# A change to a kernel

A Trainium2 kernel in Tile. Each change is traced through the code before it is run; then its result is given, and at the end why.

## The inputs

From the reference program:

~~~python
D_MODEL = 1024
BATCH = 1
SEQ = 512
DEPTH = 1
DEC_BATCH = 1
DEC_SEQ = 32
PAST_LEN = 256
CHUNK = 64
N_META = 16
D_FF = 2816
D_CONV = 1024
CONV_WIDTH = 3
N_HEADS = 16
QK_NOPE = 64
QK_ROPE = 32
QK_DIM = QK_NOPE + QK_ROPE
V_HEAD = 64
Q_LORA = 384
KV_LORA = 128
ROPE_THETA = 10000.0
RMS_EPS = 1e-6
Q_BLOCK = 128
NEG_INF = -1e30
COL_SIZES = (D_CONV, D_CONV, D_CONV, Q_LORA, KV_LORA, QK_ROPE, D_MODEL, D_MODEL)
D_IN_ALL = sum(COL_SIZES)
kernel_name = "hybrid_shortconv_mla_macaron_stream_step"
_drawn_inputs = setup_inputs
def setup_inputs(seed: int = 0) -> dict:
    key = jax.random.key(seed)
    ks = jax.random.split(key, 32)
    f32 = jnp.float32
    def nrm(k, shape, scale):
        return jax.random.normal(k, shape, f32) * scale
    def gain(k, dim):
        return 1.0 + 0.02 * jax.random.normal(k, (DEPTH, dim), f32)
    return {
        "x_prompt": nrm(ks[0], (BATCH, SEQ, D_MODEL), 1.0),
        "x_sample": nrm(ks[1], (DEC_BATCH, DEC_SEQ, D_MODEL), 1.0),
        "cache_conv": nrm(ks[2], (DEPTH, DEC_BATCH, CONV_WIDTH - 1, D_CONV), 1.0),
        "cache_kv_latent": nrm(ks[3], (DEPTH, DEC_BATCH, PAST_LEN, KV_LORA), 1.0),
        "cache_k_rope": nrm(ks[4], (DEPTH, DEC_BATCH, PAST_LEN, QK_ROPE), 1.0),
        "meta_tokens": nrm(ks[5], (N_META, D_MODEL), 1.0),
        "ffn1_norm": gain(ks[6], D_MODEL),
        "ffn1_w_gate": nrm(ks[7], (DEPTH, D_MODEL, D_FF), D_MODEL ** -0.5),
        "ffn1_w_up": nrm(ks[8], (DEPTH, D_MODEL, D_FF), D_MODEL ** -0.5),
        "ffn1_w_down": nrm(ks[9], (DEPTH, D_FF, D_MODEL), D_FF ** -0.5),
        "mix_norm": gain(ks[10], D_MODEL),
        "w_in_all": nrm(ks[11], (DEPTH, D_MODEL, D_IN_ALL), D_MODEL ** -0.5),
        "conv_w": nrm(ks[12], (DEPTH, CONV_WIDTH, D_CONV), CONV_WIDTH ** -0.5),
        "w_conv_out": nrm(ks[13], (DEPTH, D_CONV, D_MODEL), D_CONV ** -0.5),
        "q_a_norm": gain(ks[14], Q_LORA),
        "w_uq": nrm(ks[15], (DEPTH, Q_LORA, N_HEADS * QK_DIM), Q_LORA ** -0.5),
        "kv_a_norm": gain(ks[16], KV_LORA),
        "w_ukv": nrm(ks[17], (DEPTH, KV_LORA, N_HEADS * (QK_NOPE + V_HEAD)), KV_LORA ** -0.5),
        "q_norm": gain(ks[18], QK_DIM),
        "k_norm": gain(ks[19], QK_DIM),
        "w_mla_out": nrm(ks[20], (DEPTH, N_HEADS * V_HEAD, D_MODEL), (N_HEADS * V_HEAD) ** -0.5),
        "w_out_all": nrm(ks[21], (DEPTH, D_MODEL, D_MODEL), D_MODEL ** -0.5),
        "ffn2_norm": gain(ks[22], D_MODEL),
        "ffn2_w_gate": nrm(ks[23], (DEPTH, D_MODEL, D_FF), D_MODEL ** -0.5),
        "ffn2_w_up": nrm(ks[24], (DEPTH, D_MODEL, D_FF), D_MODEL ** -0.5),
        "ffn2_w_down": nrm(ks[25], (DEPTH, D_FF, D_MODEL), D_FF ** -0.5),
    }
def setup_inputs(seed=0):
    import zlib
    import numpy as np
    out = dict(_drawn_inputs(seed))
    spreads = {}
    factors = {'ffn1_norm': 4.803,
     'q_a_norm': 8.0,
     'kv_a_norm': 2.746,
     'q_norm': 8.0,
     'k_norm': 8.0,
     'ffn2_norm': 7.95,
     'cache_conv': 3.876}
    for name, (base, spread) in spreads.items():
        noise = np.random.default_rng([zlib.crc32(name.encode()), seed]).standard_normal(out[name].shape)
        drawn = base * np.exp(spread * noise) if base else spread * noise
        out[name] = __import__('jax').numpy.asarray(drawn.astype(out[name].dtype))
    for name, factor in factors.items():
        out[name] = (out[name] * factor).astype(out[name].dtype)
    return out
~~~

## The kernel

This version passes the check below. Parts that the changes do not touch are left out, as marked.

~~~python
from contextlib import ExitStack
from functools import partial
from itertools import chain
import numpy as np
import concourse.bacc as bacc
import concourse.bass as bass
import concourse.tile as tile
from concourse import mybir
from concourse._compat import with_exitstack
from concourse.bass_utils import run_bass_kernel_spmd
from concourse.masks import make_identity
F32 = mybir.dt.float32
F32R = mybir.dt.float32r
I32 = mybir.dt.int32
AF = mybir.ActivationFunctionType
ALU = mybir.AluOpType
AX = mybir.AxisListType
PSUM = bass.MemoryType.PSUM
DRAM = bass.MemoryType.DRAM
P = 128
D = 1024
KD = D // P
META, SAMP, SEQ, PAST = 16, 32, 512, 256
MS = META + SAMP
T = MS + SEQ
L = SAMP + SEQ
FF = 2816
NF = FF // P
HEADS, NOPE, ROPE, QK, VD = 16, 64, 32, 96, 64
HALF = ROPE // 2
QLORA, KVL = 384, 128
KQ = QLORA // P
EPS = 1e-6
CHUNK = 64
NOSYNC = mybir.DependencyInfo(mybir.DependencyClass.NoSync, mybir.DependencyReason.DATA)
NQ = SEQ // P
G = 4
NG = HEADS // G
OB, OC, OV = 0, D, 2 * D
OQ = 3 * D
OKV = OQ + QLORA
OGC = OKV + KVL + ROPE
OGM = OGC + D
KEYS = PAST + SAMP + META + SEQ
KP = PAST + SAMP
QP = 32
QW = QP + SAMP + SEQ
NEG = -1e30
WMAX = KD * P
OUT_ORDER = (0, 4, 1, 5, 2, 6, 3, 7)
class Pieces:
    def __init__(self, engine):
        self.engine = engine
    def __getattr__(self, name):
# ... lines 55 to 57 left out
        def pieces(out, a, b):
            n = out.shape[1]
            step = max(1, 256 // int(np.prod(out.shape[2:])))
            count = -(-n // step)
            cuts = [n * j // count for j in range(count + 1)]
            for lo, hi in zip(cuts, cuts[1:]):
                last = op(out[:, lo:hi], a[:, lo:hi], b[:, lo:hi])
            return last
        return pieces
@with_exitstack
def encoder_step(ctx: ExitStack, tc: tile.TileContext, i, o):
    nc = tc.nc
    V, S, PE, GP = nc.vector, nc.scalar, nc.tensor, Pieces(nc.gpsimd)
    def dma(out, in_):
        return nc.sync.dma_start(out, in_)
    def f(ap):
        return ap.bitcast(F32)
    gp = ctx.enter_context(tc.tile_pool(name="glob", bufs=1))
    wp = ctx.enter_context(tc.tile_pool(name="wts", bufs=3))
    dp = ctx.enter_context(tc.tile_pool(name="spill", bufs=1, space=DRAM))
    ident = gp.tile([P, P], F32, tag="ident", name="ident")
    make_identity(nc, ident)
    ones = gp.tile([P, 1], F32, tag="ones", name="ones")
    GP.memset(ones, 1.0)
    cT = gp.tile([P, 72], F32, tag="cT", name="cT")
    gkv = gp.tile([P, KVL], F32, tag="gkv", name="gkv")
    cs = gp.tile([P, 5, 2, HALF], F32, tag="cs", name="cs")
    xh = gp.tile([P, KD, T], F32R, tag="xh", name="xh")
    xl = gp.tile([P, KD, T], F32R, tag="xl", name="xl")
    r1 = gp.tile([P, 5], F32, tag="r1", name="r1")
    r2 = gp.tile([P, 5], F32, tag="r2", name="r2")
    r3 = gp.tile([P, 5], F32, tag="r3", name="r3")
    gqk = gp.tile([P, 2], F32, tag="gqk", name="gqk")
    y_dram = dp.tile([KD, P, T], F32, tag="y_dram", name="y_dram")
    cy_dram = dp.tile([KD, P, L], F32, tag="cy_dram", name="cy_dram")
    gt_dram = dp.tile([2 * KD, P, L], F32, tag="gt_dram", name="gt_dram")
    cb_dram = dp.tile([KD, P, L], F32, tag="cb_dram", name="cb_dram")
    at_dram = dp.tile([KD, P, L], F32, tag="at_dram", name="at_dram")
    G1, GM, G2, GQA, CW, CC = 0, 8, 16, 24, 27, 51
    def split(hi, lo, src, E=None):
        a = S.copy(hi, src)
        return a, (E or V).tensor_sub(lo, src, f(hi))
    def load(srcs, tiles=None, E=None):
        raw, hi, lo = tiles or (
            wp.tile([P, WMAX], F32, tag="wr", name="wr", bufs=2),
            wp.tile([P, WMAX], F32R, tag="wh", name="wh", bufs=3),
            wp.tile([P, WMAX], F32R, tag="wl", name="wl", bufs=3),
# ... lines 105 to 107 left out
        for src in srcs:
            k, c = src.shape[0] // P, src.shape[1]
            dma(
                raw[:, pos : pos + k * c].rearrange("p (k c) -> p k c", c=c),
                src.rearrange("(k p) c -> p k c", p=P),
            )
# ... lines 114 to 119 left out
            pos += k * c
        split(hi[:, :pos], lo[:, :pos], raw[:, :pos], E)
        return views[0] if len(views) == 1 else views
    def load_early(ws):
        tiles = [
            [wp.tile([P, WMAX], d, tag=t, name=t, bufs=b) for d, t, b in (
# ... lines 126 to 128 left out
        for k0, k1, E in ((0, KD // 2, V), (KD // 2, KD, GP)):
            for w, (raw, hi, lo) in zip(ws, tiles):
                c = slice(k0 * P, k1 * P)
                dma(
                    raw[:, c].rearrange("p (k c) -> p k c", c=P),
                    w[k0 * P : k1 * P].rearrange("(k p) c -> p k c", p=P),
                )
                split(hi[:, c], lo[:, c], raw[:, c], E)
        return [[t.rearrange("p (k c) -> p k c", c=P) for t in ts[1:]] for ts in tiles]
    def mm3(out, a, b, start, stop, onto=False):
        PE.matmul(out, a[0], b[0], start=start, stop=False, skip_group_check=onto)
        PE.matmul(out, a[0], b[1], start=False, stop=False, skip_group_check=onto)
        PE.matmul(out, a[1], b[0], start=False, stop=stop, skip_group_check=onto)
    def at_k(ops, k, cols=slice(None)):
        return ops[0][:, k, cols], ops[1][:, k, cols]
    def rsqrt(pool, out, v, tag):
        sh = list(v.shape)
        a = pool.tile(sh, F32, tag=tag + "a", name=tag + "a")
        b = pool.tile(sh, F32, tag=tag + "b", name=tag + "b")
        V.tensor_scalar(
            out.bitcast(I32), v.bitcast(I32), -0.5, 1597463007.0, op0=ALU.mult, op1=ALU.add
        )
        for _ in range(3):
            V.tensor_mul(a, out, out)
            V.scalar_tensor_tensor(b, a, -0.5, v, op0=ALU.mult, op1=ALU.mult)
            V.scalar_tensor_tensor(out, b, 1.5, out, op0=ALU.add, op1=ALU.mult)
# ... lines 155 to 167 left out
    def halves(ap, lo=0):
        return ap[:, lo:].rearrange("p (h n) -> p h n", n=(T - lo) // 2)
    def summed(pool, gain, lo, y):
        n = (T - lo) // 2
        KH = KD // 2
        xsh = pool.tile([P, KH, 4, n], F32R, tag="xsh", name="xsh")
        xsl = pool.tile([P, KH, 4, n], F32R, tag="xsl", name="xsl")
        def gates():
            return pool.tile([P, 2, 2 * n], F32, tag="tg", name="tg", bufs=3)
        def combine(k, after=None):
            z = gates()
            made = []
            for j in range(2):
                m = k + j * KH
                S.activation(z[:, j], y[:, m, lo:], AF.Identity, scale=cT[:, gain + m : gain + m + 1])
            c = gates().rearrange("p a (b n) -> p (a b) n", n=n)
            b11, b12, b21, b22 = (z[:, j // 2, (j % 2) * n : (j % 2 + 1) * n] for j in range(4))
            made.append(V.tensor_sub(c[:, 0], b11, b12))
# ... lines 186 to 193 left out
            if after:
                for x in made:
                    tc.add_manual_dep(x.ins, after.ins.name, NOSYNC, reason="later")
            return made[-1]
        return gates, (xsh, xsl), [partial(combine, k) for k in range(KH)]
    def ffn(pool, acc, one, wg, wu, wd, lo, y, R, w0, sums, before, done):
        n = (T - lo) // 2
        N2 = 2 * n
        KH = KD // 2
        HW = KH * P
        Rv = halves(R, lo)
        cols = [slice(lo + j * n, lo + (j + 1) * n) for j in range(2)]
        xs = (xh, xl)
        gates, (xsh, xsl), combine = sums
        a = {}
        def pair_tiles(p):
            if p not in a:
                a[p] = [
                    pool.tile([P, 2, N2], F32R, tag=t, name=t, bufs=3) for t in ("ah", "al")
                ]
            return a[p]
        def rows():
            return pool.tile([P, N2], F32, tag="tu", name="tu", bufs=2)
        def two(ap):
            return ap.rearrange("p (h n) -> p h n", n=n)
        def plain(p):
            ah, al = pair_tiles(p)
            w = w0 or [load([x[:, :P]]) for x in (wg, wu)]
            ps = [acc(), acc()]
            order = [(k, q) for k in OUT_ORDER for q in range(2)]
            if w0:
# ... lines 225 to 234 left out
            for x in (wg, wu):
                w = load([x[:, P : 2 * P]])
                ps.append(acc())
                for k in range(KD):
                    for q in range(2):
# ... lines 240 to 254 left out
        def moving(what):
            if what < 4:
                return lambda k: (xsh[:, k, what], xsl[:, k, what])
            k0, q = ((0, 0), (KH, 0), (KH, 1))[what - 4]
            return lambda k: at_k(xs, k0 + k, cols[q])
        X1, X2, X3, X4, B11, B21, B22 = (moving(j) for j in range(7))
        def fetch(w, p):
            c0 = 2 * p * P
            raw = [
                wp.tile([P, WMAX], F32, tag="wr", name="wr", bufs=2),
                pool.tile([P, WMAX], F32, tag="wq", name="wq", bufs=2),
            ]
            for j, t in enumerate(raw):
                c = c0 + (1 - j) * P
                dma(
                    t.rearrange("p (k c) -> p k c", c=P),
                    w[:, c : c + P].rearrange("(k p) c -> p k c", p=P),
                )
            return raw
        made_hi = []
        def operands(raw, after=None):
            def parts(*args):
                views, made = halved(*args)
                steps.extend(made)
                return views
            steps = []
            a11, a12, a21, a22 = (t[:, h * HW : (h + 1) * HW] for t in raw for h in range(2))
            sums = [pool.tile([P, 2 * HW], F32, tag="ws", name="ws", bufs=2) for _ in range(2)]
            s1, s3, s2, s4 = (t[:, h * HW : (h + 1) * HW] for t in sums for h in range(2))
            A = parts(raw[0], wp, "w", 3)
            steps.append(V.tensor_add(s1, a21, a22))
            steps.append(V.tensor_add(s3, a21, a11))
            B = parts(sums[0], pool, "y", 3)
# ... lines 288 to 291 left out
            if after:
                for j, x in enumerate(steps):
                    tc.add_manual_dep(x.ins, after[j > 1].ins.name, NOSYNC, reason="later")
            return views
        def halved(src, where, tag, bufs):
            hi, lo = (
                where.tile(list(src.shape), F32R, tag=tag + t, name=tag + t, bufs=bufs)
                for t in "hl"
            )
            made = split(hi, lo, src)
            return [
                [t[:, h * HW : (h + 1) * HW].rearrange("p (k c) -> p k c", c=P) for t in (hi, lo)]
                for h in range(src.shape[1] // HW)
            ], made
        def product(out, w, x, first=True):
            for k in range(KH):
                mm3(out, at_k(w, k), x(k), first and k == 0, k == KH - 1, not first)
        def kept(src):
            t = pool.tile([P, n], F32, tag="kept", name="kept", bufs=4)
            S.copy(t, src)
            return t
        def job(p, ops, finish, into):
# ... lines 314 to 327 left out
            u3 = pool.tile([P, n], F32, tag="kept", name="kept", bufs=4)
# ... lines 329 to 337 left out
        def plain_job(p, w, finish, into):
            out = into()
            for j in range(2):
                ops = load([w[:, (2 * p + j) * P : (2 * p + j + 1) * P]])
                ps = acc()
                for k in range(KD):
                    for q in range(2):
                        mm3(ps[:, q, :n], at_k(ops, k), at_k(xs, k, cols[q]), k == 0, k == KD - 1)
                S.copy(two(out(j)), ps[:, :, :n])
                yield
            finish()
            yield
        G = {}
        def gate_job(p, ops):
            def into():
                G[p] = gates()
                return lambda j: G[p][:, j]
            def finish():
                g = G[p]
                V.tensor_mul(g, g, R[:, None, lo:].to_broadcast([P, 2, N2]))
                S.activation(g, g, AF.Silu)
            return job(p, ops, finish, into) if ops else plain_job(p, wg, finish, into)
        def up_job(p, ops):
            u = []
            def into():
                u.extend(rows() for _ in range(2))
                return lambda j: u[j]
            def finish():
                ah, al = pair_tiles(p)
                for j in range(2):
                    V.tensor_mul(u[j], u[j], G[p][:, j])
                    split(ah[:, j], al[:, j], u[j], V if p == NF // 2 - 1 else GP)
            return job(p, ops, finish, into)
        def down(pairs, last):
            nf = 2 * len(pairs)
            r0 = 2 * pairs[0] * P
            group = {2: 4, 4: 2, 6: 1}[nf]
            ws = {}
            def weights(m):
                ws[m // group] = load([wd[r0 : r0 + nf * P, m * P : (m + group) * P]])
            def open_(m):
                if m and m % group == 0:
                    weights(m)
                return acc()
            def part(ps, m, j0, j1):
                w = ws[m // group]
                mc = slice((m % group) * P, (m % group + 1) * P)
                for j in range(j0, j1):
                    ah, al = a[pairs[j // 2]]
                    for q in range(2):
                        x = slice(q * n, (q + 1) * n)
                        mm3(
                            ps[:, q, :n], (w[0][:, j, mc], w[1][:, j, mc]),
                            (ah[:, j % 2, x], al[:, j % 2, x]), j == 0, j == nf - 1,
                        )
            def close(ps, m):
                t = two(rows())
                V.scalar_tensor_tensor(t, ps[:, :, :n], 0.5, Rv, op0=ALU.mult, op1=ALU.mult)
                V.tensor_add(halves(y[:, m], lo), halves(y[:, m], lo), t)
                if last:
                    done(m)
            weights(0)
            yield
            ahead = 2 if last else 0
            opened = []
            for m in range(ahead):
# ... lines 404 to 413 left out
            for m in range(ahead, KD):
# ... lines 415 to 417 left out
                yield
            if last:
                done(KD)
        chunks = [[0, 1], [2, 3], [4, 5], [6, 7], [8, 9, 10]]
# ... lines 422 to 430 left out
        for x, (make, w, p) in enumerate(jobs):
# ... lines 432 to 442 left out
            if x + 1 < len(jobs):
                ops = operands(raws[x + 1], combine and x == 0 and made[-2:])
                if "u3" in G:
                    tc.add_manual_dep(made_hi[0].ins, G["u3"].ins.name, NOSYNC, reason="later")
# ... lines 447 to 462 left out
    def gained(m, ysrc, gain, lo, sq, tmp):
        g = cT[:, gain + m : gain + m + 1]
        S.activation(xh[:, m, lo:], ysrc, AF.Identity, scale=g)
        V.scalar_tensor_tensor(
            xl[:, m, lo:], ysrc, g, f(xh[:, m, lo:]), op0=ALU.mult, op1=ALU.subtract
        )
        if m == 0:
            GP.tensor_mul(sq[:, lo:], ysrc, ysrc)
        else:
            GP.tensor_mul(tmp[:, lo:], ysrc, ysrc)
            GP.tensor_add(sq[:, lo:], sq[:, lo:], tmp[:, lo:])
    def token_rstd(pool, ps, sq, rstd, meta):
        ms = pool.tile([P, 5], F32, tag="ms", name="ms")
# ... lines 476 to 481 left out
        if meta:
            sqm = pool.tile([P, MS], F32, tag="sqm", name="sqm")
# ... lines 484 to 492 left out
    R1 = gp.tile([P, T], F32, tag="R", name="R1", bufs=2)
    R2 = gp.tile([P, T], F32, tag="R", name="R2", bufs=2)
    kvt = gp.tile([P, 5, KVL + ROPE], F32, tag="kvt", name="kvt")
    with ExitStack() as es:
        pool = es.enter_context(tc.tile_pool(name="ffn1", bufs=1, reuse_waits="tile"))
        y = pool.tile([P, KD, T], F32, tag="y", name="y")
        craw = pool.tile([P, P], F32, tag="craw", name="craw")
        qkr = pool.tile([2, QK], F32, tag="qkr", name="qkr")
        xp = pool.tile([P, 4, D], F32, tag="xsh", name="xp")
        xm = pool.tile([P, D], F32, tag="xsl", name="xm")
        ss = pool.tile([P, 5], F32, tag="ss", name="ss")
        ms1 = pool.tile([P, 5], F32, tag="ms", name="ms1")
        wg, wu, wd = (i[f"ffn1_w_{x}"][0] for x in ("gate", "up", "down"))
        psum1 = es.enter_context(tc.tile_pool(name="ps1", bufs=2, space=PSUM, reuse_waits="tile"))
        def acc():
            return psum1.tile([P, 2, 512], F32, tag="acc", name="acc")
        with tc.tile_pool(name="ps0", bufs=4, space=PSUM, reuse_waits="tile") as psum:
            def px():
                return psum.tile([P, 512], F32, tag="px", name="px")
            def rows(src, r, n):
                dma(craw[r : r + n], src)
# ... lines 514 to 546 left out
            for t, step in enumerate((3, 5, 8, 10, 6)):
                junk = pool.tile([P, D], F32, tag="tg", name="junk", bufs=3)
# ... lines 549 to 551 left out
                tc.add_manual_dep(x.ins, steps[step].ins.name, NOSYNC, reason="later")
            V.tensor_scalar(ms1, ss, 1.0 / D, EPS, op0=ALU.mult, op1=ALU.add)
            rsqrt(pool, r1, ms1, "nr")
        psum2 = es.enter_context(tc.tile_pool(name="ps1b", bufs=1, space=PSUM, reuse_waits="tile"))
        def one(tag):
            return psum2.tile([P, 512], F32, tag=tag, name=tag, bufs=2 if tag == "b" else 1)
        def before(step):
# ... lines 559 to 569 left out
            else:
                last = spread(one("b1"), one("b2"), r1, R1, MS, True)
                n = CC + 16
                ps = one("b")
# ... lines 574 to 577 left out
                V.tensor_copy(gqk[:QK], ps[:QK, :2])
                return last
        late = {}
        def done(m):
            if m == 0:
                late["yms"] = pool.tile([P, KD, MS], F32, tag="zh", name="yms")
                late["sq"] = pool.tile([P, T], F32, tag="xsl", name="sq")
                late["tmp"] = pool.tile([P, T], F32, tag="tg", name="sqt", bufs=3)
                late["wkv"] = pool.tile([P, KD, KVL + ROPE], F32, tag="xsh", name="wkv")
# ... lines 587 to 592 left out
            if m == KD - 2:
# ... lines 594 to 596 left out
                GP.memset(kvt[:, 4], 0.0)
        ffn(pool, acc, one, wg, wu, wd, 0, y, R1, w0, summed(pool, G1, 0, y), before, done)
        sq, wkv, yms = late["sq"], late["wkv"], late["yms"]
        for ts in ((0, 1), (2, 3), (4,)):
            ps = acc()
            for k0, k1 in ((0, KD - 1), (KD - 1, KD)):
                for t in ts:
# ... lines 604 to 610 left out
            for t in ts:
                n = P if t < 4 else MS
                S.copy(kvt[:n, t], ps[:n, t % 2, : KVL + ROPE])
        ps = acc()
        token_rstd(pool, ps[:, 0], sq, r2, True)
    es_early = ExitStack()
    early = es_early.enter_context(
        tc.tile_pool(name="early", bufs=1, side="right", reuse_waits="tile")
    )
    es_back = ctx.enter_context(ExitStack())
    with ExitStack() as es:
        pool = es.enter_context(tc.tile_pool(name="mix", bufs=1, reuse_waits="tile"))
        psum = es.enter_context(tc.tile_pool(name="ps2", bufs=2, space=PSUM, reuse_waits="tile"))
        def bank(tag):
            return psum.tile([P, 512], F32, tag=tag, name=tag)
        NL = L // 2
        KR = QK + 4
        MR = 96
        qh = early.tile([P, KQ, L], F32R, tag="qh", name="qh")
        ql = early.tile([P, KQ, L], F32R, tag="ql", name="ql")
        sqw = early.tile([P, 5 * G * QK], F32, tag="sqw", name="sqw")
        kvh = early.tile([P, 7 * P], F32R, tag="kvh", name="kvh")
        kvl = early.tile([P, 7 * P], F32R, tag="kvl", name="kvl")
        RR = early.tile([P, T], F32, tag="RR", name="RR")
        kpe = early.tile([P, 7, ROPE], F32, tag="kpe", name="kpe")
        sqq = early.tile([P, L], F32, tag="c1", name="sqq")
        NC = (T - META + 4) // 2
        EX = SEQ + 2 + SAMP + 2
        ext = early.tile([P, EX], F32, tag="ext", name="ext")
        cv = early.tile([P, EX - 2], F32, tag="cv", name="cv")
        rt = [early.tile([P, 5 * G * HALF], F32, tag=f"rt{j}", name="rt") for j in range(4)]
        pc = early.tile([P, 2, KVL], F32, tag="sqk", name="pc")
        dma(pc, i["cache_kv_latent"][0, 0].rearrange("(t p) c -> p t c", p=P))
        dma(kpe[:, 5:7], i["cache_k_rope"][0, 0].rearrange("(t p) c -> p t c", p=P))
        def q_latent(m):
            w = load([i["w_in_all"][0, :, OQ + m * P : OQ + (m + 1) * P]])
            g = cT[:, GQA + m : GQA + m + 1]
            for q in range(2):
                ps = bank("f")[:, :NL]
                c = slice(q * NL, (q + 1) * NL)
                x = slice(META + q * NL, META + (q + 1) * NL)
                for k in range(KD):
                    mm3(ps, at_k(w, k), at_k((xh, xl), k, x), k == 0, k == KD - 1)
# ... lines 654 to 675 left out
        q_latent(0)
        spread(bank("t"), bank("t"), r2, R2)
        GP.tensor_mul(RR, R2, R2)
        V.tensor_mul(kvt, kvt, r2[:, :, None].to_broadcast([P, 5, KVL + ROPE]))
# ... lines 680 to 682 left out
        sk = pool.tile([P, 5], F32, tag="sk", name="sk")
        rk5 = pool.tile([P, 5], F32, tag="rk5", name="rk5")
# ... lines 685 to 693 left out
        ssr = pool.tile([P, 7], F32, tag="ssr", name="ssr")
        sqr = pool.tile([P, 7, ROPE], F32, tag="sqr", name="sqr")
# ... lines 696 to 705 left out
        q_latent(1)
        ps = bank("t")
        for t in range(4):
            PE.transpose(ps[:, t * P : (t + 1) * P], kvt[:, t, :KVL], ident)
        split(kvh[:, :512], kvl[:, :512], ps)
        ps = bank("t")
        PE.transpose(ps[:, :MS], kvt[:MS, 4, :KVL], ident[:MS, :MS])
        for t in range(2):
# ... lines 714 to 717 left out
        kTh = pool.tile([P, KEYS], F32R, tag="kTh", name="kTh")
        kTl = pool.tile([P, KEYS], F32R, tag="kTl", name="kTl")
        qTh = pool.tile([P, QW], F32R, tag="qTh", name="qTh")
        qTl = pool.tile([P, QW], F32R, tag="qTl", name="qTl")
        NV = [META + (t + 1) * P for t in range(NQ)]
        PO = [sum(NV[:t]) for t in range(NQ)]
        pws = [pool.tile([P, sum(NV)], F32, tag=f"pw{j}", name="pw") for j in range(2)]
        NT = [512 - j * P for j in range(NQ)]
        pTh = [pool.tile([P, n], F32R, tag=f"pTh{j}", name="pTh") for j, n in enumerate(NT)]
        pTl = [pool.tile([P, n], F32R, tag=f"pTl{j}", name="pTl") for j, n in enumerate(NT)]
        pM = pool.tile([MR, 512], F32R, tag="pM", name="pM")
        NS = 2 * SAMP
        sTh = pool.tile([P, 3, NS], F32R, tag="sTh", name="sTh")
        sTl = pool.tile([P, 3, NS], F32R, tag="sTl", name="sTl")
        cm = pool.tile([P, KEYS + QW], F32, tag="K", name="cm", bufs=2)[QK:KR]
# ... lines 733 to 739 left out
        gs = pool.tile([P, 1], F32, tag="gs", name="gs")
# ... lines 741 to 743 left out
        ncv = pool.tile([P, 4, KD], F32, tag="ncv", name="ncv")
        C0 = META - 4
        st = {}
        def win(c):
            return i["w_in_all"][0, :, c : c + P]
        def w_mla(m):
            return i["w_mla_out"][0, :, m * P : (m + 1) * P]
        def conv_c(c):
            def use(q, ps, x):
                if q == 0:
                    st["c1"] = early.tile([P, 2 * NC], F32, tag="c1", name="c1")
                V.tensor_mul(st["c1"][:, q * NC : (q + 1) * NC], ps, RR[:, x])
            return win(OC + c * P), C0, NC, use
# ... lines 757 to 772 left out
                S.activation(cv, ext[:, : EX - 2], AF.Identity, scale=taps[0])
                tap = c1[:, : EX - 2]
                for j in (1, 2):
                    S.activation(tap, ext[:, j : j + EX - 2], AF.Identity, scale=taps[j])
                    GP.tensor_add(cv, cv, tap)
            return win(OV + c * P), C0, NC, use
        def conv_b(c):
            def use(q, ps, x):
                if q == 0:
                    st["b1"] = pool.tile([P, L], F32, tag="b1", name="b1")
                b1 = st["b1"]
                V.tensor_mul(b1[:, q * NL : (q + 1) * NL], ps, R2[:, x])
                if q == 1:
                    GP.tensor_mul(b1[:, :SAMP], b1[:, :SAMP], cv[:, SEQ + 2 :])
                    GP.tensor_mul(b1[:, SAMP:], b1[:, SAMP:], cv[:, :SEQ])
                    dma(cy_dram[c], b1)
            return win(OB + c * P), META, NL, use
        def spilled(w, dst, scaled):
            def use(q, ps, x):
                if q == 0:
                    st["b1"] = pool.tile([P, L], F32, tag="b1", name="b1")
                b1 = st["b1"][:, q * NL : (q + 1) * NL]
                if scaled:
                    V.tensor_mul(b1, ps, R2[:, x])
                else:
                    S.copy(b1, ps)
                if q == 1:
                    dma(dst, st["b1"])
            return w, META, NL, use
        def stream():
            units = []
            for c in range(KD):
                units += [conv_c(c), conv_v(c), conv_b(c)]
            units += [spilled(win(OGC + m * P), gt_dram[m], True) for m in range(2 * KD)]
            units += [
                spilled(i["w_conv_out"][0, :, m * P : (m + 1) * P], cb_dram[m], False)
                for m in range(KD)
            ]
            block = lambda u: load([u[0]], E=GP)
            w = block(units[0])
            for n, (_, lo, wd, use) in enumerate(units):
                if n == 5 * KD:
                    for k in range(KD):
                        raw = early.tile([P, L], F32, tag=("c1", "cv", "ext")[k % 3], name="raw")
                        dma(raw, cy_dram[k])
                        split(xh[:, k, META:], xl[:, k, META:], raw)
                for q in range(2):
                    ps = bank("f")[:, :wd]
                    x = slice(lo + q * wd, lo + (q + 1) * wd)
                    for k in range(KD):
                        mm3(ps, at_k(w, k), at_k((xh, xl), k, x), k == 0, k == KD - 1)
                        if (q, k) == (0, 3) and n + 1 < len(units):
                            nxt = block(units[n + 1])
                        yield 0.345
                    use(q, ps, x)
                done_units.append(n)
                w = nxt
        def first_outs():
            for m in range(AHEAD):
                w = load([w_mla(m)], E=GP)
                if m == 0:
                    t = psum.tile([P, 2, 512], F32, tag="s", name="s", bufs=1)
                    ps = [t[:, q, :NL] for q in range(2)]
                else:
                    ps = [bank("f")[:, :NL] for q in range(2)]
                outs.append((w, ps))
                for k in range(KD - 1):
                    for q in range(2):
                        x = slice(q * NL, (q + 1) * NL)
                        mm3(ps[q], at_k(w, k), at_k((vh, vl), k, x), k == 0, False)
                        yield 0.345
        def last_outs():
            for m, (w, ps) in enumerate(outs):
                for q in range(2):
                    x = slice(q * NL, (q + 1) * NL)
                    mm3(ps[q], at_k(w, KD - 1), at_k((vh, vl), KD - 1, x), False, True)
                    V.tensor_mul(gates[m][:, x], ps[q], gates[m][:, x])
                V.tensor_add(gates[m], gates[m], convs[m])
        AHEAD = 2
        outs = []
        done_units = []
        filler = chain(stream(), first_outs())
        debt = [0.0]
        def fill(us):
            debt[0] += us
            while debt[0] > 0:
                t = next(filler, None)
                if t is None:
                    return
                debt[0] -= t
        def expand_kv(pr, us):
            kw = load(
                [i["w_ukv"][0, :, pr * 2 * P : (pr + 1) * 2 * P]],
                [
                    pool.tile([P, 2 * P], d, tag=t, name=t)
                    for d, t in ((F32, "wkr"), (F32R, "wkh"), (F32R, "wkl"))
                ],
            )
            K = pool.tile([P, 7, 2, QK], F32, tag="K", name="K", bufs=2)
            VV = pool.tile([P, 7, 2, 2, VD], F32R, tag="VV", name="VV", bufs=2)
            Vh, Vl = VV[:, :, :, 0], VV[:, :, :, 1]
            for t in range(7):
                ps = bank("acc")[:, : 2 * P]
                c = slice(t * P, (t + 1) * P)
                mm3(ps, (kvh[:, c], kvl[:, c]), at_k(kw, 0), True, True)
                ps = ps.rearrange("p (h c) -> p h c", c=P)
                S.copy(K[:, t, :, :NOPE], ps[:, :, :NOPE])
                split(Vh[:, t], Vl[:, t], ps[:, :, NOPE:])
                fill(us)
            VM = pool.tile([MR, 2, VD], F32R, tag="VM", name="VM", bufs=2)
            for j, v in enumerate((Vh, Vh, Vl)):
                GP.tensor_copy(VM[32 * j : 32 * (j + 1)], f(v[32:64, 4]))
            sq = early.tile([P, 7, 2, NOPE], F32, tag="sqk", name="sqk")
            GP.tensor_mul(sq, K[:, :, :, :NOPE], K[:, :, :, :NOPE])
            vk = pool.tile([P, 7, 2], F32, tag="vk", name="vk")
            rk = pool.tile([P, 7, 2], F32, tag="rk", name="rk")
            V.reduce_sum(vk, sq, axis=AX.X)
            V.tensor_add(vk, vk, ssr[:, :, None].to_broadcast([P, 7, 2]))
            V.tensor_scalar(vk, vk, 1.0 / QK, EPS, op0=ALU.mult, op1=ALU.add)
            rsqrt(pool, rk, vk, "ka")
            V.tensor_mul(
                K[:, :, :, :NOPE], K[:, :, :, :NOPE],
                rk[:, :, :, None].to_broadcast([P, 7, 2, NOPE]),
            )
            V.tensor_mul(
                K[:, :, :, NOPE:], kpe[:, :, None, :].to_broadcast([P, 7, 2, ROPE]),
                rk[:, :, :, None].to_broadcast([P, 7, 2, ROPE]),
            )
            return K, VV, VM
        def expand_q(g, us):
            w = load(
                [i["w_uq"][0, :, g * G * QK : (g + 1) * G * QK]],
                [sqw]
                + [early.tile([P, KQ * G * QK], F32R, tag=t, name=t) for t in ("wqh", "wql")],
            )
            Q = pool.tile([P, 5, G, QK], F32, tag="Q", name="Q", bufs=2)
            for t in range(5):
                ps = bank("acc")[:, : G * QK]
                c = slice(SAMP + t * P, SAMP + (t + 1) * P) if t < 4 else slice(0, P)
                for k in range(KQ):
                    mm3(ps, at_k((qh, ql), k, c), at_k(w, k), k == 0, k == KQ - 1)
                S.copy(Q[:, t], ps.rearrange("p (h c) -> p h c", c=QK))
                fill(us)
# ... lines 916 to 918 left out
            vq = pool.tile([P, 5, G], F32, tag="vq", name="vq")
            rr = pool.tile([P, 5, G], F32, tag="rr", name="rr")
# ... lines 921 to 936 left out
        def turn(h, K, Q, us):
            e = h % 2
            h = h % G
            pk = bank("acc")
            for t in range(4):
                PE.transpose(pk[:QK, t * P : (t + 1) * P], K[:, t, e], ident)
# ... lines 943 to 946 left out
            )
            pk = bank("acc")
            for t in range(4):
                PE.transpose(pk[:QK, t * P : (t + 1) * P], Q[:, t, h], ident)
            cq = slice(QP + SAMP, QW)
            split(qTh[:QK, cq], qTl[:QK, cq], pk[:QK])
            fill(us)
            pk = bank("acc")
            for t in range(2):
                PE.transpose(pk[:QK, t * P : (t + 1) * P], K[:, 5 + t, e], ident)
# ... lines 957 to 966 left out
        def score(out, q0, k0, n):
            mm3(
                out,
                (qTh[:KR, q0 : q0 + P], qTl[:KR, q0 : q0 + P]),
                (kTh[:KR, k0 : k0 + n], kTl[:KR, k0 : k0 + n]),
                True,
                True,
            )
        def pv(t):
            return pws[h % 2][:, PO[t] : PO[t] + NV[t]]
        def soft(nm, sm, col, src, dst, rows=slice(0, P)):
            V.tensor_reduce(
                nm[rows, col : col + 1], src, axis=AX.XY if len(src.shape) == 3 else AX.X,
                op=ALU.max, negate=True,
            )
            return S.activation(
                dst, src, AF.Exp, bias=nm[rows, col : col + 1], accum_out=sm[rows, col : col + 1]
            )
        def sample_values(VV, at, pS):
            n = 2 * SAMP
            ps = bank("t")
            for j in range(2):
                PE.transpose(
# ... lines 990 to 994 left out
            fill(1.4)
            ov = bank("t")
            for j, (t, r) in enumerate(((5, P), (6, P), (4, SAMP))):
                mm3(
# ... lines 999 to 1004 left out
            so = pool.tile([2 * SAMP, P], F32, tag="so", name="so")
            S.copy(so, ov[:n, :P])
            ov = bank("t")
            PE.transpose(ov[:, :n], so, ident[:n, :n])
            for h in range(2):
                half = slice(h * VD, (h + 1) * VD)
                V.tensor_copy(at[half, :SAMP], ov[half, h * SAMP : (h + 1) * SAMP])
        KV = {0: expand_kv(0, 0.4)}
        ps = bank("t")
        for t in range(4):
            PE.matmul(
# ... lines 1016 to 1019 left out
        mq = pool.tile([P, 5], F32, tag="mq", name="mq")
        rq = pool.tile([P, 5], F32, tag="rq", name="rq")
        rq2 = pool.tile([P, 5], F32, tag="rq2", name="rq2")
# ... lines 1023 to 1032 left out
        rsqrt(pool, rq, mq, "kr")
        V.tensor_mul(rq, rq, r2)
        V.tensor_mul(rq2, rq, rq)
        Qs = {0: expand_q(0, 0.1)}
        fill(17.0)
        turn(0, KV[0][0], Qs[0], 2.6)
        fill(0.8)
        for h in range(HEADS):
            g, pr, e = h // G, h // 2, h % 2
            if e == 0:
                at = pool.tile([P, L], F32, tag="at", name="at")
                pS = pool.tile([P, KP], F32, tag="pS", name="pS")
            K, VV, VM = KV[pr]
            pw = pws[e]
            nm = pool.tile([P, 5], F32, tag="nm", name="nm", bufs=2)
            sm = pool.tile([P, 5], F32, tag="sm", name="sm", bufs=2)
            inv = pool.tile([P, 5], F32, tag="inv", name="inv", bufs=2)
            q0 = QP + SAMP
            ps = psum.tile([P, 2, 512], F32, tag="s", name="s", bufs=1)
            score(ps[:, 0, :192], q0, KP, 192)
            score(ps[:, 0, 192 : 192 + NV[1]], q0 + P, KP, NV[1])
            score(ps[:, 1, : NV[2]], q0 + 2 * P, KP, NV[2])
            soft(nm, sm, 0, ps[:, 0, : NV[0]], pv(0))
            soft(nm, sm, 1, ps[:, 0, 192 : 192 + NV[1]], pv(1))
            soft(nm, sm, 2, ps[:, 1, : NV[2]], pv(2))
            rows = slice(SAMP * e, SAMP * (e + 1))
            pss = bank("t")
            score(pss[:, :KP], QP - SAMP * e, 0, KP)
            fill(3.8)
            ps = psum.tile([P, 2, 512], F32, tag="s", name="s", bufs=1)
            n = NV[3] // 2
            for j in range(2):
                score(ps[:, j, :n], q0 + 3 * P, KP + j * n, n)
            soft(nm, sm, 3, ps[:, :, :n], pv(3).rearrange("p (j n) -> p j n", n=n))
            V.reciprocal(inv[:, :4], sm[:, :4])
            for t in range(NQ - 1, -1, -1):
                V.tensor_scalar_mul(pv(t), pv(t), inv[:, t : t + 1])
            last = soft(nm, sm, 4, pss[rows, :KP], pS[rows], rows)
            V.reciprocal(inv[rows, 4:5], sm[rows, 4:5])
            V.tensor_scalar_mul(pS[rows], pS[rows], inv[rows, 4:5])
            if h + 1 < HEADS:
                turn(h + 1, KV[(h + 1) // 2][0], Qs[(h + 1) // G], 2.6)
            if h % G == 1 and g + 1 < NG:
                Qs[g + 1] = expand_q(g + 1, 0.0)
            elif e == 0 and pr + 1 < HEADS // 2:
                KV[pr + 1] = expand_kv(pr + 1, 0.3)
            else:
                fill(2.2)
            if h == HEADS - 2:
                while len(done_units) <= 5 * KD:
                    next(filler)
                es_early.close()
                back = es_back.enter_context(
                    tc.tile_pool(name="back", bufs=1, side="right", reuse_waits="tile")
                )
                vh = back.tile([P, KD, L], F32R, tag="vh", name="vh")
                vl = back.tile([P, KD, L], F32R, tag="vl", name="vl")
                raws = [back.tile([P, L], F32, tag=f"raw{j}", name="raw") for j in range(3)]
                mixed = [back.tile([P, L], F32, tag=f"mixed{j}", name="mixed") for j in range(2 * AHEAD)]
                gates, convs = mixed[:AHEAD], mixed[AHEAD:]
                for k in range(KD - 1):
                    raw = raws[k % 3]
                    dma(raw, at_dram[k])
                    split(vh[:, k], vl[:, k], raw)
            if h == HEADS - 1:
                def behind(x):
                    tc.add_manual_dep(x.ins, last.ins.name, NOSYNC, reason="later")
                for m in range(AHEAD):
                    sc = back.tile([P, L], F32, tag=f"raw{m}", name="sc")
                    dma(sc, gt_dram[m])
                    behind(S.activation(sc, sc, AF.Sigmoid))
                    dma(convs[m], cb_dram[m])
                    GP.tensor_mul(convs[m], convs[m], sc)
                    dma(gates[m], gt_dram[KD + m])
                    behind(S.activation(gates[m], gates[m], AF.Sigmoid))
            for j in range(NQ):
                ps = bank("t")
                for t in range(j, NQ):
                    a = PO[t] + META + j * P
                    PE.transpose(ps[:, (t - j) * P : (t - j + 1) * P], pw[:, a : a + P], ident)
                split(pTh[j], pTl[j], ps[:, : NT[j]])
                fill(0.5)
            ps = bank("t")
            for t in range(NQ):
                PE.transpose(
                    ps[:32, t * P : (t + 1) * P], pw[:, PO[t] : PO[t] + 32], ident
                )
            S.copy(pM[:32], ps[:32])
            V.tensor_sub(pM[32:64], ps[:32], f(pM[:32]))
            S.copy(pM[64:], ps[:32])
            fill(1.0)
            ov = bank("t")
            for j in range(NQ):
                vj = VV[:, j, e].rearrange("p s c -> p (s c)")
                for x in (pTh[j], pTl[j]):
                    PE.matmul(ov[:, 512 - NT[j] :], vj, x, start=j == 0 and x is pTh[j], stop=j == NQ - 1 and x is pTl[j])
            PE.matmul(ov[:VD], VM[:, e], pM, start=False, stop=True, skip_group_check=True)
            half = slice(e * VD, (e + 1) * VD)
            other = slice((1 - e) * VD, (2 - e) * VD)
            S.copy(at[half, SAMP:], ov[other])
            V.tensor_add(at[half, SAMP:], ov[half], at[half, SAMP:])
            if e:
                sample_values(VV, at, pS)
                if pr < KD - 1:
                    dma(at_dram[pr], at)
                else:
                    split(vh[:, pr], vl[:, pr], at)
            fill(0.6)
        fill(1e9)
        last_outs()
        ps = bank("t")
        PE.transpose(ps[: 4 * KD, :P], ncv.rearrange("p j c -> p (j c)"), ident)
        nco = pool.tile([4 * KD, P], F32, tag="nco", name="nco")
        V.tensor_copy(nco, ps[: 4 * KD, :P])
        for j in range(2):
            dma(o[2][0, 0, j].rearrange("(c p) -> c p", p=P), nco[j * KD : (j + 1) * KD])
            dma(o[5][0, 0, j].rearrange("(c p) -> c p", p=P), nco[(2 + j) * KD : (3 + j) * KD])
    with ExitStack() as es:
        es2 = es.enter_context(ExitStack())
        yp = es.enter_context(tc.tile_pool(name="y2", bufs=1, reuse_waits="tile"))
        y = yp.tile([P, KD, T], F32, tag="y", name="y")
        sq = yp.tile([P, T], F32, tag="sq", name="sq")
        psum = es2.enter_context(tc.tile_pool(name="ps3", bufs=4, space=PSUM, reuse_waits="tile"))
        late = es2.enter_context(tc.tile_pool(name="late", bufs=1, reuse_waits="tile"))
        tmp = late.tile([P, T], F32, tag="sqt", name="sqt")
        R3 = gp.tile([P, T], F32, tag="R", name="R3", bufs=2)
        NL = L // 2
        def two(ap):
            return ap.rearrange("p (h n) -> p h n", n=NL)
        def w_out(m):
            return i["w_out_all"][0, :, m * P : (m + 1) * P]
        def project(w, ops, k0=0, k1=KD, into=None):
            w, ps = into or (load([w]), psum.tile([P, 2, 512], F32, tag="acc", name="late"))
            for k in range(k0, k1):
                for q in range(2):
                    x = slice(q * NL, (q + 1) * NL)
                    mm3(ps[:, q, :NL], at_k(w, k), at_k(ops, k, x), k == 0, k == KD - 1)
            return ps[:, :, :NL] if k1 == KD else (w, ps)
        def gate(m):
            sg = late.tile([P, L], F32, tag="sg", name="sg", bufs=4)
            dma(sg, gt_dram[m])
            S.activation(sg, sg, AF.Sigmoid)
            return sg
        mh = late.tile([P, KD, L], F32R, tag="mh", name="mh")
        ml = late.tile([P, KD, L], F32R, tag="ml", name="ml")
        for m in range(AHEAD):
            split(mh[:, m], ml[:, m], gates[m])
        for m in range(AHEAD, KD):
            sc = gate(m)
            cb = late.tile([P, L], F32, tag="cb", name="cb", bufs=2)
            dma(cb, cb_dram[m])
            GP.tensor_mul(cb, cb, sc)
            sg = gate(KD + m)
            ps = project(w_mla(m), (vh, vl))
            V.tensor_mul(two(sg), ps, two(sg))
            V.tensor_add(sg, sg, cb)
            split(mh[:, m], ml[:, m], sg)
        es_back.close()
        es_sums = es.enter_context(ExitStack())
        xpool = es_sums.enter_context(
            tc.tile_pool(name="sums", bufs=1, side="right", reuse_waits="tile")
        )
        gates, X, combine = summed(xpool, G2, META, y)
        sums = gates, X, []
        opened = []
        for j, m in enumerate(OUT_ORDER):
            if j == 0:
                opened = [project(w_out(x), (mh, ml), 0, KD - 1) for x in (0, 4)]
            if j < 2:
                ps = project(None, (mh, ml), KD - 1, KD, opened[j])
            else:
                ps = project(w_out(m), (mh, ml))
            yo = late.tile([P, L], F32, tag="yo", name="yo", bufs=2)
            dma(yo, y_dram[m, :, META:])
# ... lines 1207 to 1211 left out
        pool = es.enter_context(tc.tile_pool(name="ffn2", bufs=1, reuse_waits="tile"))
        psum = es.enter_context(tc.tile_pool(name="ps4", bufs=2, space=PSUM, reuse_waits="tile"))
        def acc():
            return psum.tile([P, 2, 512], F32, tag="acc", name="acc")
        def one(tag):
            return psum.tile([P, 512], F32, tag=tag, name=tag, bufs=2 if tag == "b" else 1)
        def before(step):
            if step == 0:
                token_rstd(pool, one("b"), sq, r3, False)
            else:
                return spread(one("b1"), one("b2"), r3, R3, SAMP)
        def emit(m):
# ... lines 1224 to 1230 left out
            ot = pool.tile([P, 4, P], F32, tag="tu", name="ot", bufs=2)
            os = pool.tile([SAMP, P], F32, tag="kept", name="os", bufs=4)
# ... lines 1233 to 1237 left out
        def done(m):
            if m > 0:
                emit(m - 1)
        ffn(
            pool, acc, one, i["ffn2_w_gate"][0], i["ffn2_w_up"][0], i["ffn2_w_down"][0],
            META, y, R3, None, sums, before, done,
        )
_OUTS = [
# ... lines 1246 to 1264 left out
def build(inputs):
    nc = bacc.Bacc("TRN2", target_bir_lowering=False, num_devices=1, dynamic_dma_scratch_size=1024)
    arrays, ins = {}, {}
    for name, a in list(inputs.items()) + list(constants().items()):
        a = np.ascontiguousarray(a)
        arrays[f"in_{name}_dram"] = a
        ap = nc.dram_tensor(
            f"in_{name}_dram", a.shape, mybir.dt.from_np(a.dtype), kind="ExternalInput"
        ).ap()
        ins[name] = ap
    outs = [
        nc.dram_tensor(f"out_{n}_dram", s, F32, kind="ExternalOutput").ap()
        for n, s in enumerate(_OUTS)
    ]
    with tile.TileContext(nc, schedule_with_timeline_sim=True) as tc:
        encoder_step(tc, ins, outs)
    return nc, arrays
def kernel(**inputs):
    nc, arrays = build(inputs)
    r = run_bass_kernel_spmd(nc, [arrays], core_ids=[0])
    return tuple(r.results[0][f"out_{n}_dram"] for n in range(len(_OUTS)))
~~~

## The check

Each version is built for the chip and then run in the instruction-level simulator with its race detector on. The run must end, and the outputs must be finite and agree with the reference within bounds. A version can fail by a data race, a semaphore race, a deadlock, NaN or inf, wrong values, a read of memory that it has not written, or a refusal by the build. The simulator fills memory that was never written with NaN and refuses most reads of bytes that still belong to an earlier tile. Tile gives a tile its slot at its first write; tiles of one tag take their slots in the order in which the code first writes them, while other ready work may be reordered; a deadlock over slots is found when the kernel is built.

## Change 1, to the kernel above

~~~diff
--- before.py
+++ after.py
@@ -834,7 +834,7 @@
                     t = psum.tile([P, 2, 512], F32, tag="s", name="s", bufs=1)
                     ps = [t[:, q, :NL] for q in range(2)]
                 else:
-                    ps = [bank("f")[:, :NL] for q in range(2)]
+                    ps = [bank("f" if m == 1 else "acc")[:, :NL] for q in range(2)]
                 outs.append((w, ps))
                 for k in range(KD - 1):
                     for q in range(2):
@@ -848,7 +848,7 @@
                     mm3(ps[q], at_k(w, KD - 1), at_k((vh, vl), KD - 1, x), False, True)
                     V.tensor_mul(gates[m][:, x], ps[q], gates[m][:, x])
                 V.tensor_add(gates[m], gates[m], convs[m])
-        AHEAD = 2
+        AHEAD = 3
         outs = []
         done_units = []
         filler = chain(stream(), first_outs())
~~~

### Trace

1. The diff, in order.
 - Hunk 1: in `first_outs`, the two PSUM banks of `m == 1` stay on tag "f"; any other m > 0 takes "acc".
 - Hunk 2: `AHEAD` goes from 2 to 3. This touches `outs`, the held `wh`/`wl` slots, `mixed` (six tiles), tags `raw0..raw2`, DRAM rows `gt_dram[2]`, `gt_dram[10]`, `cb_dram[2]`, and both `range(AHEAD)` loops in the last block.

2. PSUM size. Pool "ps2" has tags f, t, acc with two banks each, and "s" with one two-bank slot: 6 + 2 = 8 banks. No tag is added. m=0 holds "s", m=1 holds both f, m=2 holds both acc. `NL` = 272 fp32 fits a bank.

3. Does anyone want "acc" after m=2 holds it until `last_outs`? Its printed users are `expand_kv`, `expand_q` and `turn`. At h=14 `turn(15)` is written before `vh` exists. At h=15 `if h + 1 < HEADS` is false and the branches fall to `fill(2.2)`. Later code uses `bank("t")`. `first_outs` takes "s" first, which must already come after h=15's second score tile; m=2 comes later still. No slot cycle.

4. Weights: `wh` and `wl` have bufs=3. `outs` now holds m=0, 1, 2, which is all three. The m=2 load can wait for the last stream unit's slot, whose readers precede it. No other `load` into these tags is written before `last_outs`; the next is `project(w_mla(3), ...)`, after the last readers. `wr` is freed by each split. This closes.

5. Accumulation. Each q has its own bank, k=0 starts, k=0..6 run early, and k=7 closes in `last_outs`. An open m=2 group shares no bank with another group, so no start flag clears its bits.

6. SBUF. back: vh and vl 2*17408 = 34816, raws 6528, mixed 6*2176 = 13056, total 54400 B. early, printed tiles: 13056 + 7680 + 7168 + 2240 + 896 + 2192 + 2192 + 2184 + 5120 + 3584 + 9216 = 55528 B. The new pool stays below the closed one on the same side. In the last block: glob about 45.6 K, wts 32768, y2 20160, late 54464, back 54400, about 207.4 K bytes against about 228 K. It fits.

7. Tag `raw2` exists among the three raws; its old tile's last use is k=5's split, and `sc` waits on that. gates = mixed[:3], convs = mixed[3:], disjoint. `split(mh[:, m]...)` covers 0..2 and the loop resumes at 3.

8. Is `cb_dram[2]` written before h=15 reads it? Its writer is unit 42. A unit is 16 yields of 0.345 = 5.52 us, and unit 42 is done after 16*43+1 = 689 nexts. The `while` guarantees only 41 units, 657 nexts. Then follow fills 4*0.5 + 1.0 + 0.6 at h=14, and 3.8 + 2.2 at h=15: 9.6 us, about 28 nexts, 685. If the `while` is what binds, the row is four yields short, a read of an unwritten row. `cb_dram[1]` needs 673 and is covered.

9. Does the `while` bind? Printed fills before it: 2.8 + 0.5 + 17 + 0.8 = 21.1; heads 0..13 give 14*7.4 = 103.6, branches 23.5, samples 9.8; h=14 gives 6.0. The sum is 164, plus 16 turns at 2.6 for each fill in `turn`. One fill per turn gives 205.6 us (37 units, the loop binds); two give 247 us (44.8 units, `cb_dram[2]` long written). `turn` is partly left out, as are `expand_q` and `sample_values`; the printed lines show one fill.

10. Which pace fits the rest? The stream is 48*5.52 = 265 us. With two fills per turn the total at the end of the last head is about 262 us, so `first_outs`, which avoids k=7 because head 15 finishes late, falls just there. With one fill about four units would remain behind the last head and that care would serve little. This favours the faster pace without proving it. `gt_dram[2]` and `gt_dram[10]` are units 26 and 34, written either way.

11. Engines. The added Sigmoids follow `last` on ScalarE; the added GpSimd multiply uses SBUF only; VectorE multiplies PSUM by SBUF. All are legal. The new waits point to earlier work.

12. Forecast: slots, banks and space close. The riskiest new access is `dma(convs[m], cb_dram[m])` at m=2; unit 42's `dma(dst, st["b1"])` covers it if the filler runs ahead of the `while`, which is more likely than not. A pass is expected; otherwise the first failure would be a read of an unwritten DRAM row.

Verdict before the run: it passes the check (chance of passing: 64 in 100).

### Result

The version produced NaN or inf.

~~~text
NonfiniteError: cb_dram_82 has 69632 nan elements, 100%
~~~

## Trying a fix

Step 8 found this: the 69632 NaN elements of `cb_dram_82` are one whole row, 128 * 544, so `cb_dram[2]` was read before unit 42 wrote it. The `while` stops at 41 units; `AHEAD = 3` needs 43, so its bound has to follow `AHEAD`.

~~~diff
--- before.py
+++ after.py
@@ -1080,5 +1080,5 @@
                 fill(2.2)
             if h == HEADS - 2:
-                while len(done_units) <= 5 * KD:
+                while len(done_units) < 5 * KD + AHEAD:
                     next(filler)
                 es_early.close()
~~~

Exit now requires 43 finished units, so the DMA into `cb_dram[2]` is issued before head 15 reads the row. The extra units 41 and 42 use only tags already in use and stop short of `first_outs`, which needs `vh`. The build had already accepted slots and space. What remains is a second fault behind the NaN, in the held m=2 group or in left-out lines; steps 3 to 7 make that unlikely. Chance of passing: 92 in 100.

The patched version passed the check.

The run confirms that two more guaranteed units, 41 and 42, are enough, and that the held m = 2 group and the slots pass as well; it does not time anything, and the patched version was not run on a chip. The patch cures the fault and keeps `AHEAD = 3`. It gives up some freedom to spread those units over heads 14 and 15. By the code, a second loop with this bound directly before the h = 15 loads would also do, if the old `while` stays in front of `es_early.close()`, since unit 40 first takes tiles from that pool; this form was not run.

## Why change 1 failed

Tile derives a load's dependency from the stores that stand before it in the order in which the code emits them. A store that the generator emits after the load cannot order it, and the load takes unwritten bytes.

Before the change, the `while` guaranteed 657 calls of `next` and the later fills brought this to about 685. `cb_dram[1]` needs 673, so that margin protected it.

The order comes from the code; the NaN fill is the simulator's rule. A chip would be harmed too (not run): the load would take whatever HBM held, and `convs[2]` would be wrong without an error.

The trace in hindsight. Step 8 found the right line and count: 685 against 689. Step 9 also counted correctly that the printed fills give 205.6 us, or 37 units, so the `while` binds. Step 10 then favoured a second fill in `turn`, arguing from the intent behind `first_outs` stopping short of k = 7. That is a guess about tuning, not a line of code.

The printed code gave a test, although parts of `turn`, `expand_q` and `sample_values` are left out. The total at the read is 205.6 + 9.6 = 215.2 us, while 689 yields need about 237.7, so more than 22 us of unprinted fill was required. The NaN shows that the left-out lines did not supply it. The guard's comparison also does not move with `AHEAD`.

Step 12 called it more likely than not that the filler runs ahead, against the printed count. Its fallback, a read of an unwritten DRAM row, was the right fault; the check reports it as NaN. The closings on PSUM, weight slots and space agree with the patched version, which passed with both hunks of the change kept.

To carry over. When a change raises how many spilled rows are loaded early while a generator emits their stores, count the generator steps guaranteed before the load against the step that emits the last row's store. Rest that count on printed fills, not on the tuning's apparent intent.
